# A change to a kernel

A Trainium2 kernel in raw Bass. Each change is traced through the code before it is run; then its result is given, and at the end why.

## The inputs

From the reference program:

~~~python
D_MODEL = 1024
BATCH = 1
SEQ = 1024
DEPTH = 2
N_HEADS = D_MODEL // 128
QK_NOPE_DIM = 64
QK_ROPE_DIM = 32
QK_HEAD_DIM = QK_NOPE_DIM + QK_ROPE_DIM
V_HEAD_DIM = 64
ATTN_WIDTH = N_HEADS * V_HEAD_DIM
Q_LORA_RANK = D_MODEL // 4
KV_LORA_RANK = D_MODEL // 4
ROPE_THETA = 10000.0
Q_BLOCK = 128
FOURIER_WIDTH = D_MODEL // 2
FOURIER_GROUP_DIM = 128
N_FOURIER_GROUPS = FOURIER_WIDTH // FOURIER_GROUP_DIM
N_BRANCHES = 2
NORM_EPS = 1e-6
IN_WIDTH = (Q_LORA_RANK + KV_LORA_RANK + QK_ROPE_DIM + ATTN_WIDTH
            + 2 * FOURIER_WIDTH + N_BRANCHES * D_MODEL)
DEPTH_2 = 1
D_MIX = D_MODEL
ATT_HEADS = 8
ATT_HEAD_DIM = 64
ATT_WIDTH = ATT_HEADS * ATT_HEAD_DIM
KV_LATENT = 128
IDX_HEADS = 8
IDX_DIM = 32
TOPK_MAX = 256
SSM_WIDTH = D_MIX - ATT_WIDTH
GROUP_CH = 16
N_GROUPS = SSM_WIDTH // GROUP_CH
STATE = 64
DT_MIN = 0.001
DT_MAX = 0.1
LN_EPS = 1e-5
RMS_EPS = 1e-6
DEEPNORM_ALPHA = (2 * DEPTH_2) ** 0.25
DEEPNORM_BETA = (8 * DEPTH_2) ** -0.25
def setup_inputs(seed=0):
    out = dict(first_inputs(seed))
    for name, value in second_inputs(seed + 1).items():
        if name != "x":
            out[name + "_2"] = value
    return out
def setup_inputs(seed=0):
    import zlib
    import numpy as np
    out = dict(_drawn_inputs(seed))
    spreads = {}
    factors = {'norm_g': 4.479,
     'q_latent_g': 8.0,
     'kv_latent_g': 8.0,
     'w_uq': 3.597,
     'w_ukv': 3.25,
     'q_head_g': 8.0,
     'k_head_g': 8.0,
     'w_attn_proj': 3.245,
     'b_merge': 8.0,
     'kv_norm_g_2': 8.0,
     'w_uk_2': 3.288,
     'w_uv_2': 2.678,
     'log_dt_2': 64.0,
     'a_re_2': 64.0,
     'a_im_2': 64.0,
     'b_re_2': 64.0,
     'b_im_2': 64.0,
     'c_re_2': 64.0,
     'c_im_2': 64.0,
     'b_glu_2': 64.0,
     'ln_b_2': 5.699}
    for name, (base, spread) in spreads.items():
        noise = np.random.default_rng([zlib.crc32(name.encode()), seed]).standard_normal(out[name].shape)
        drawn = base * np.exp(spread * noise) if base else spread * noise
        out[name] = __import__('jax').numpy.asarray(drawn.astype(out[name].dtype))
    for name, factor in factors.items():
        out[name] = (out[name] * factor).astype(out[name].dtype)
    return out
~~~

## The kernel

This version passes the check below. Parts that the changes do not touch are left out, as marked.

~~~python
from contextlib import ExitStack
import numpy as np
import concourse.bass as bass
from concourse import mybir
ALU = mybir.AluOpType
ACT = mybir.ActivationFunctionType
AX = mybir.AxisListType
F32 = mybir.dt.float32
F32R = mybir.dt.float32r
P = 128
S = 1024
D = 1024
NT = S // P
KD = D // P
L = 2
H = 8
QL = KVL = 256
NOPE, ROPE, VD = 64, 32, 64
QK = NOPE + ROPE
HR = ROPE // 2
AW = H * VD
FW = 512
FG = FW // P
# ... lines 24 to 29 left out
UNITS = H * NT
N_ROWS = KD + 4 + 2 * KD
ROUND = [1 + 2 * NT, 2 * NT, 8, NT, 4 * NT, NT + 1, 8, 0, 8, 8, 8 * KD, 2 * NT]
FIXED = [UNITS // 2, 0, UNITS // 2, 0, UNITS + 1, UNITS + 1, H + 1, 4 * H - 2]
CHUNKS = [(3, "c"), (1, "u"), (2, "up"), (1, "dft"), (1, "zf"), (1, "za")]
CHUNKS += [(4, f"gate{m}") for m in range(KD)] + [(1, "out0"), (1, "out1")]
W_SLOTS = 2
C_COLS = QL + KVL + ROPE
# ... lines 38 to 42 left out
CH, NG, NST = 16, 32, 64
# ... lines 44 to 46 left out
NPAIR = NG // 2
HP = NPAIR // 4
# ... lines 49 to 53 left out
NIDX = C2_GA - C2_C
# ... lines 55 to 62 left out
SEARCHED = (7, 6, 5)
SEARCH_STEPS = 32
START = [("x", 0)] + [s for t in range(NT - 1) for s in (("x", t + 1), ("c", t))] + [("c", NT - 1)]
X_FIRST = 2
C_PIECES = {(0, 0): 1, (0, 4): 2, (0, 7): 3, (1, 0): 4, (1, 4): 5}
# ... lines 68 to 80 stand in the diff
def y_parts(m):
    return [(0, 8)] if m < 3 else [(0, 2), (m, 8)] if m < 7 else [(7, 8)]
def y_back(m):
    return 2 * max(0, m - 2) + 2 * (m == 7)
class Banks:
    def __init__(self, full, free):
        self.full, self.free = full, free
        self.n = [1] * 8
    def count(self, b):
        return self.n[b]
    def take(self, b):
        self.n[b] += 1
        return self.n[b] - 1
    def skip(self, n):
        for i in range(n):
            self.n[i % 8] += 1
class Steps:
    def __init__(self, eng, sem):
        self.eng, self.sem, self.n = eng, sem, 0
# ... lines 100 to 107 left out
def build(nc, a, out):
    with ExitStack() as ctx:
        def sb(name, shape, dt=F32):
            return ctx.enter_context(nc.sbuf_tensor(name, shape, dt))
        def sb2(name, rounded, shape):
            with nc.sbuf_tensor(name, shape, F32) as plain:
                pass
            return plain, sb(rounded, shape, F32R)
        def sem(name):
            return ctx.enter_context(nc.semaphore(name))
        PS = ctx.enter_context(nc.psum_tensor("PS", [P, 8, 512], F32))
        hT, hHi = sb2("hT", "hHi", [P, KD, S])
        R0, uHi = sb2("R0", "uHi", [P, 8, 1024])
        R1, hLo = sb2("R1", "hLo", [P, 8, 1024])
        R2a, R2aR = sb2("R2a", "R2aR", [P, 4, 1024])
        R2b, R2bR = sb2("R2b", "R2bR", [P, 4, 1024])
        R3a, R3aR = sb2("R3a", "R3aR", [P, 4, 1024])
        R3b, R3bR = sb2("R3b", "R3bR", [P, 4, 1024])
        W, WR = sb2("W", "WR", [P, W_SLOTS, KD * C_COLS])
# ... lines 127 to 133 stand in the diff
        rows = rows_cos[:, 0:P]
        cosT = rows_cos[:, P:2 * P].rearrange("p (t c) -> p t c", t=NT)
        sinT = sb("sinT", [P, NT, HR])
        eps = sb("eps", [P, 1])
        pT = sb("pT", [P, N_ROWS])
        gq = sb("gq", [P, QK])
        gk = sb("gk", [P, QK])
        ssx = sb("ssx", [P, NT])
        rsx = sb("rsx", [P, NT])
        ssc = sb("ssc", [P, 2 * NT])
        ssh = sb("ssh", [P, 2, NT, H])
        rsh = sb("rsh", [P, 2, NT, H])
        kpe = sb("kpe", [P, NT, ROPE])
        kro = sb("kro", [P, NT, ROPE])
        rt, rtR = sb2("rt", "rtR", [P, 4, NT, HR])
        rtp = sb("rtp", [P, 4, NT, HR])
        negm = sb("negm", [P, UNITS])
        sums = sb("sums", [P, 2 * UNITS])
        rsum, rinv = sums[:, 0:UNITS], sums[:, UNITS:2 * UNITS]
        mark = sb("mark", [P, 1])
        epsl = sb("epsl", [P, 1])
# ... lines 155 to 158 left out
        uT = R3a
        once = R3b
        cHi, cLo = R2aR, R2bR
        fold = R3a[:, :, :].rearrange("p g (e s) -> p g e s", e=4)
        V = R2a[:, :, :].rearrange("p a b -> p (a b)").rearrange("p (j c) -> p j c", j=NT)
        fT = R3b
        odd = R3a[:, 0:2, :].rearrange("p a b -> p (a b)").rearrange("p (g s) -> p g s", g=FG)
        v_mid = R3a[0:1, 2, 0:512]
        r0 = R0[:, :, :].rearrange("p a b -> p (a b)")
        r1 = R1[:, :, :].rearrange("p a b -> p (a b)")
        q_tok = r0[:, 0:NT * H * QK].rearrange("p (t c) -> p t c", t=NT)
        stage = r0[:, NT * H * QK:NT * H * QK + 2 * NT * P].rearrange("p (s t c) -> p s t c", s=2, t=NT)
        tmp = r0[:, NT * H * QK:NT * H * QK + 1024].rearrange("p (i c) -> p i c", i=2)
        k_tok = r1[:, 0:4096].rearrange("p (t h c) -> p t h c", t=NT, h=H)
        v_tok = r1[:, 4096:8192].rearrange("p (t h c) -> p t h c", t=NT, h=H)
        r2a = R2a[:, :, :].rearrange("p a b -> p (a b)")
        Pb = [R2b[:, 0, :], R2b[:, 1, :]]
        PT = [R2b[:, 2, :], R2b[:, 3, :]]
# ... lines 177 to 182 stand in the diff
        mT = R0
        yLo = [R2aR[:, k, :] for k in range(4)] + [R3bR[:, k, :] for k in range(4)]
        yHi = [R3aR[:, 2 + j, :] if j < 2 else uHi[:, j, :] for j in range(8)]
        hTmp = [uHi[:, k, :] for k in range(KD)]
        uwHi = [R3bR[:, 2 - 2 * i, :].rearrange("p (k c) -> p k c", k=8) for i in range(2)]
# ... lines 188 to 191 left out
        cw_q7 = rtR[:, :, :, :].rearrange("p a b c -> p (a b c)")[:, 0:QL + ROPE].unsqueeze(1)
        cw_kv = cw[:, 4096 - KD * KVL:4096].rearrange("p (k c) -> p k c", k=KD)
        cwLo = WR[:, 0, :].rearrange("p (k c) -> p k c", k=KD)
        cwRaw = W[:, 0, :].rearrange("p (k c) -> p k c", k=KD)
        junk = rtp[:, :, :, :].rearrange("p a b c -> p (a b c)")
        wqHi = WR[:, 1, 0:2 * H * QK].rearrange("p (k c) -> p k c", k=2)
        wkvHi = WR[:, 1, 2304:4352].rearrange("p (k c) -> p k c", k=2)
# ... lines 199 to 208 left out
        sg = R3a[:, :, :].rearrange("p a b -> p (a b)").rearrange("p (i c) -> p i c", c=512)
        def flat(t):
            return t[:, :, :].rearrange("p a b -> p (a b)")
        r3a, r3b, r2b, hTf = flat(R3a), flat(R3b), flat(R2b), flat(hT)
# ... lines 213 to 240 left out
            m = 4 * (i % 2) + i // 2
            return w[:, 1, 0:4096].rearrange("p (k c) -> p k c", k=4)[:, :, m * P:(m + 1) * P]
        prow = r3b[:, 3328:3712].rearrange("p (i c) -> p i c", i=3)
        lrow = r3b[0:NPAIR, 3712:3714]
        drow = r3b[0:NG, 3716:3716 + CH]
# ... lines 246 to 252 stand in the diff
        apow = kpe[:, :, :].rearrange("p a b -> p (a b)").rearrange("p (i q j) -> p i q j", i=2, q=NPAIR)
        def part(t, lo, f, n=1024):
            return t[:, lo + n * (f % 2):lo + n * (f % 2) + n]
        G = [part(r3b, 0, f).rearrange("p (i q j c) -> p i q j c", i=2, q=HP, j=CL) for f in range(2)]
        st_ = [part(r3b, 0, f).rearrange("p (i q c) -> p i q c", i=2, q=HP) for f in range(2)]
# ... lines 258 to 271 left out
        qT2 = R3a
        wuk = r2b[:, 3072:3584]
        wukT = CT.rearrange("p i q c -> p (i q c)").rearrange("p (m c) -> p m c", m=4)
# ... lines 275 to 283 left out
        ki4Hi = flat(R3bR)[:, 2304:2304 + KD * 4 * ID].rearrange("p (k c) -> p k c", k=KD)
# ... lines 285 to 287 left out
        r0R, r2aR, r2bR, r3aR, r3bR = flat(uHi), flat(R2aR), flat(R2bR), flat(R3aR), flat(R3bR)
# ... lines 289 to 291 left out
        stageT = r0R[:, NT * H * QK:NT * H * QK + 2 * NT * P].rearrange("p (s t c) -> p s t c", s=2, t=NT)
# ... lines 293 to 303 left out
        full = [sem(f"bank_full{b}") for b in range(8)]
        free = [sem(f"bank_free{b}") for b in range(8)]
# ... lines 306 to 328 left out
        s_odd = sem("odd_part_copied")
        s_sq = sem("head_squares_ready")
        s_ss = sem("head_sums_ready")
        s_ssall = sem("all_head_sums_ready")
        s_hstd = sem("head_std_ready")
# ... lines 334 to 339 stand in the diff
        s_rsw = sem("sums_written")
        s_bc = sem("sums_spread")
        s_ulo = sem("h_rest_ready_for_u")
        s_uwhi = sem("u_weights_rounded")
        s_uwlo = sem("u_weights_rest_ready")
# ... lines 345 to 414 left out
        def w_tile(eng, l, i, m):
            s = loaded(eng, l, i)
            return W[:, s, 0:4096].rearrange("p (k c) -> p k c", k=8)[:, :, m * P:(m + 1) * P]
# ... lines 418 to 420 left out
        def up_weights(slot):
            return [slot[:, 0:2 * H * QK]] + [slot[:, 2 * H * QK + k * 1024:2 * H * QK + (k + 1) * 1024] for k in range(2)]
        def w_row(eng, l, i, k):
            return W[:, loaded(eng, l, i), k * 512:(k + 1) * 512]
        def unit_weights(eng, l, c):
# ... lines 426 to 428 left out
            return W[:, s, (c % 2) * 1024:(c % 2 + 1) * 1024].rearrange("p (k c) -> p k c", k=8)
        def y_weights(w, l, m, lo, hi):
            return w[:, (6 + m) % W_SLOTS, 2048 + lo * P:2048 + hi * P]
        def y_weights_hi(l, m, lo, hi):
            return WR[:, (6 + m) % W_SLOTS, 3072 + lo * P:3072 + hi * P]
# ... lines 434 to 436 left out
        def key_weights(eng):
            eng.wait_ge(w_in_slot[0], 16 * (L * W_DMAS[0] + 3))
            w = W[:, 0, 0:KD * NIDX].rearrange("p (k c) -> p k c", k=KD)[:, :, NIDX - ID:NIDX]
# ... lines 440 to 443 left out
        def _(pe):
            bk = Banks(full, free)
            pe.wait_ge(s_ident, 17)
            pe.wait_ge(s_init, 3)
            def begin(b):
                pe.wait_ge(free[b], bk.take(b))
                return PS[:, b, :]
            def turn(o, x):
                return pe.transpose(o.bitcast(F32R), x, identR[:, :])
            def weights(l, i):
                s = i % W_SLOTS
                pe.wait_ge(w_in_slot[s], 16 * (l * W_DMAS[s] + sum(n for n, _ in CHUNKS[s:i + 1:W_SLOTS])))
                return W[:, s, :]
# ... lines 457 to 479 left out
            for l in range(L):
                if l == 0:
                    rows_turn(0)
                for i, (what, t) in enumerate(START):
# ... lines 484 to 489 left out
                    for j, (lo, hi) in enumerate(((0, QL + ROPE), (QL + ROPE, C_COLS))):
# ... lines 491 to 507 left out
                for m in range(4):
# ... lines 509 to 512 left out
                    for n in range(2):
                        b = 2 * m + n
                        o = begin(b)
                        ns = slice(n * 512, (n + 1) * 512)
                        for k in range(KD):
                            if m == n == 0:
                                pe.wait_ge(s_ulo, l * KD + k + 1)
                            mm = pe.matmul(o, uwHi[m % 2][:, k, :], uHi[:, k, ns], start=(k == 0), stop=False)
                            if m == n == k == 0:
                                mm.then_inc(w_used[0], 1)
                            mm = pe.matmul(o, uwHi[m % 2][:, k, :], hLo[:, k, ns], start=False, stop=False)
                            if n == k == 0 and m > 0:
                                mm.then_inc(s_uwdone, 1)
                            mm = pe.matmul(o, uwLo[m % 2][:, k, :], uHi[:, k, ns], start=False, stop=(k == 7))
                        mm.then_inc(full[b], 1)
                wqLo = WR[:, 0, 0:2 * H * QK].rearrange("p (k c) -> p k c", k=2)
                wkvLo = WR[:, 0, 2 * H * QK:2 * H * QK + 2048].rearrange("p (k c) -> p k c", k=2)
                for i in range(4 * NT):
                    kv, t, j = i // 16, i % 16 // 2, i % 2
                    w, whi, wlo = ((4 * QK, wqHi, wqLo), (512, wkvHi, wkvLo))[kv]
# ... lines 533 to 536 left out
                    for k in range(2):
                        ch, cl = cHi[:, 2 * kv + k, t * P:(t + 1) * P], cLo[:, 2 * kv + k, t * P:(t + 1) * P]
                        cols = slice(j * w, (j + 1) * w)
# ... lines 540 to 548 left out
                for j in range(NT):
                    o = begin(j % 8)
                    e, s0 = j // 4, (j % 2) * P
                    for g in range(FG):
# ... lines 553 to 559 left out
                for g in range(FG):
                    mm = pe.matmul(o[0:1, g * P:(g + 1) * P], u_mid[:, g, 0:1], dft_d[:, 0:P], start=True, stop=True)
# ... lines 562 to 565 left out
                for g in range(FG):
                    gs = slice(g * P, (g + 1) * P)
# ... lines 568 to 580 left out
                def qk_turn(h, i):
                    pe.wait_ge(s_stage, l * 2 * H + 2 * h + i // 2 + 1)
                    b = turn_bank(h, i)
# ... lines 584 to 590 left out
                def scores(u):
                    h, t = u // NT, u % NT
                    b = 2 * (u % 2)
                    if u < 2:
                        pe.wait_ge(free[b + 1], bk.count(b + 1))
                    begin(b)
                    if t == 0:
                        for i in range(4):
# ... lines 599 to 608 stand in the diff
                    for j in range(2):
                        o = begin(4 + j)
                        for k in range(4):
                            c = 4 * j + k
                            mm = turn(o[:, k * P:(k + 1) * P], PbT[u % 2][:, c * P:(c + 1) * P])
                        mm.then_inc(full[4 + j], 1)
                    pt_count.append((bk.count(4), bk.count(5)))
                def pv_pair(u):
# ... lines 617 to 621 left out
                    at_ = slice((t // 2) * P, (t // 2 + 1) * P)
                    for k in range(NT):
                        for e in range(2):
                            mm = pe.matmul(PS[e * VD:(e + 1) * VD, 6, at_], v_tok[:, k, h, :],
# ... lines 626 to 643 left out
                def unit(c, n, o, last_used=None, part=range(KD)):
                    ns = slice(n * 512, (n + 1) * 512)
                    if n == part[0] == 0:
                        pe.wait_ge(s_wlo, l * N_SPLIT + c + 1)
                    for k in part:
# ... lines 649 to 653 left out
                        hi = hTmp[k][:, ns] if early else hHi[:, k, ns]
# ... lines 655 to 657 left out
                        mm = pe.matmul(o, wHi[c % 2][:, k, :], hLo[:, k, ns], start=False, stop=False)
# ... lines 659 to 675 left out
                for m in range(KD):
# ... lines 677 to 688 left out
                    for br in range(2, 4):
                        for n in range(2):
                            b = 4 * n + br
                            o = begin(b)
                            ns = slice(n * 512, (n + 1) * 512)
                            x = [oT, fT][br - 2]
                            for k in range(4):
                                j = 4 * (br - 2) + k
                                if m <= Y_LAST[j]:
                                    wh = y_weights_hi(l, m, j, j + 1)
                                    mm = pe.matmul(o, wh, yHi[j][:, ns], start=(k == 0), stop=False)
                                    if (br, n, k) == (2, 0, 0):
                                        mm.then_inc(s_wdone, 1)
                                    pe.matmul(o, wh, yLo[j][:, ns], start=False, stop=False)
                                    mm = pe.matmul(o, y_weights(WR, l, m, j, j + 1), yHi[j][:, ns],
                                                   start=False, stop=(k == 3))
                                else:
                                    mm = pe.matmul(o, g[:, 16 + j, :], x[:, k, ns], start=(k == 0), stop=(k == 3))
# ... lines 707 to 709 left out
                for k in range(KD):
                    pe.wait_ge(s_olo, l * 2 * KD + k + 1)
                    pe.wait_ge(s_min, l * KD + k + 1)
                    for t in range(NT):
                        o = begin(t) if k == 0 else PS[:, t, :]
                        ts_ = slice(t * P, (t + 1) * P)
                        mm = pe.matmul(o, mHi[:, k, ts_], woHi[l][k], start=(k == 0), stop=False)
                        if t == k == 0:
                            mm.then_inc(w_used[1], 1)
                        mm = pe.matmul(o, mLo[:, k, ts_], woHi[l][k], start=False, stop=False)
                        if t == 0 and k > 0:
                            mm.then_inc(s_oused, 1)
                        mm = pe.matmul(o, mHi[:, k, ts_], woLo[l][k], start=False, stop=(k == 7))
# ... lines 723 to 725 left out
                for t in range(NT):
# ... lines 727 to 732 left out
                    ts_ = slice(t * P, (t + 1) * P)
                    for k in range(KD):
                        if t == 0:
                            pe.wait_ge(s_olo, l * 2 * KD + KD + k + 1)
                        mm = pe.matmul(o, mHi[:, k, ts_], woHi[l][KD + k], start=(k == 0), stop=False)
# ... lines 738 to 741 left out
                        mm = pe.matmul(o, mLo[:, k, ts_], woHi[l][KD + k], start=False, stop=False)
                        if t == k == 0:
                            mm.then_inc(s_oused, 1)
                        mm = pe.matmul(o, mHi[:, k, ts_], woLo[l][KD + k], start=False, stop=(k == 7))
                    mm.then_inc(full[t], 1)
                    if l == L - 1 and t == 1:
# ... lines 748 to 750 left out
                        for i in range(3):
                            pe.transpose(o[:, i * NPAIR:(i + 1) * NPAIR], prow[0:NPAIR, i, :],
                                         ident[0:NPAIR, 0:NPAIR])
# ... lines 754 to 760 left out
            def weights2(i):
                sl = i % W_SLOTS
                pe.wait_ge(w_in_slot[sl], 16 * (L * W_DMAS[sl] + i // W_SLOTS + (3 if sl == 0 else 1)))
                return W[:, sl, :]
# ... lines 765 to 768 left out
            for m, n, b in IDX_GROUPS:
# ... lines 770 to 772 left out
                for k in range(KD):
                    hi, lo = (qiHi[m][:, k, :], idx_weights(WR, m)[:, k, :]) if m < 2 else (ki4Hi[:, k, :], ki4Lo[:, k, :])
# ... lines 775 to 808 left out
            def s5_kernel(f):
# ... lines 810 to 821 left out
                for k in range(HP):
                    qq = f * HP + k
                    for lo, hi in ((0, CH), (CH, P)):
                        for j, (ct, ca) in enumerate(((CT[:, 0, qq, :], ca_re[p]), (CT[:, 1, qq, :], ca_ni[p]))):
                            for i in range(2):
                                r_ = slice(NST * i, NST * i + NST)
                                c = ct[r_] if lo == 0 else ca[r_, k, 0:CL - 1, :]
                                mm = pe.matmul(PS[0:CH, 2 + i, k * P + lo:k * P + hi], Bb[r_, j, qq, :], c,
# ... lines 830 to 845 left out
            def s5_outputs(f):
# ... lines 847 to 855 left out
                for k in range(HP):
                    for j, ca in enumerate((ca_re[p], ca_ni[p])):
                        for i in range(2):
                            r_ = slice(NST * i, NST * i + NST)
                            mm = pe.matmul(PS[:, 6 + i, k * P:(k + 1) * P], X[p][r_, j, k, :], ca[r_, k, :, :],
# ... lines 861 to 867 left out
            def index_scores(i):
                t, m, n = BATCHES[i]
                w = batch_width(t, n)
                ts_, ks_ = slice(t * P, (t + 1) * P), slice(n * 512, n * 512 + w)
                for j in range(4):
                    begin(j)
                for e, (x, y) in enumerate(((qi_hi, ki_hi), (qi_hi, ki_lo), (qi_lo, ki_hi))):
                    for j in range(4):
                        r_ = slice(ID * j, ID * (j + 1))
                        mm = pe.matmul(PS[:, j, 0:w], x[r_, m, ts_], y[r_, ks_], start=(e == 0), stop=(e == 2))
# ... lines 878 to 881 left out
            for i in range(len(BATCHES)):
                index_scores(i)
                for q in u_steps(i):
                    j, k = q // KD, q % KD
                    o = begin(4 + j % 4) if k == 0 else PS[:, 4 + j % 4, :]
# ... lines 887 to 937 left out
            for m in range(4):
                pe.wait_ge(s2_gwlo, 2 * m + 2)
                for n in range(2):
                    ns = slice(n * 512, (n + 1) * 512)
                    for br in range(2):
                        b = (4 * m + 2 * n + br) % 8
                        o = begin(b)
                        hi, lo = gluHi[(2 * m + br) % 4], glu_weights(WR, 2 * m + br)
                        for k in range(4):
                            mm = pe.matmul(o, hi[:, k, :], y2Hi[:, k, ns], start=(k == 0), stop=False)
                            if m == n == br == k == 0:
                                mm.then_inc(w_used[0], 1)
                            pe.matmul(o, hi[:, k, :], y2Lo[:, k, ns], start=False, stop=False)
                            mm = pe.matmul(o, lo[:, k, :], y2Hi[:, k, ns], start=False, stop=(k == 3))
# ... lines 952 to 962 left out
            for h in range(H):
                for n in range(2):
# ... lines 965 to 967 left out
                    marks["ql", h, n] = bk.count(b)
                    r_ = slice(VD * (h % 2), VD * (h % 2) + VD)
# ... lines 970 to 973 left out
            def scores2(u):
# ... lines 975 to 982 left out
                for n in range((w + 511) // 512):
                    mm = pe.matmul(PS[:, b + n, 0:min(512, w - 512 * n)], qlT[:, h, t * P:(t + 1) * P],
# ... lines 985 to 1022 left out
            def out_half(t, n, half):
# ... lines 1024 to 1027 left out
                wo = k_of(weights2(6 + n)) if t == half == 0 else k_of(W[:, n, :])
                o = begin(6 + n) if half == 0 else PS[:, 6 + n, :]
# ... lines 1030 to 1051 left out
            last = slice((NT - 1) * P, NT * P)
            def last_ssm(n, k0):
                o = begin(n) if k0 == 4 else PS[:, n, :]
                for k in (k0, k0 + 1):
                    pe.matmul(o, mix[:, k, last], k_of(W[:, n, :])[:, k, :], start=(k == 4), stop=False)
            def last_att(n):
                for k in range(4):
                    mm = pe.matmul(PS[:, n, :], mix[:, k, last], k_of(W[:, n, :])[:, k, :], start=False, stop=(k == 3))
# ... lines 1060 to 1071 left out
        def _(sp):
            sp.dma_start(identP[:, :], a["c_ident"]).then_inc(s_ident, 16)
            def tables_in():
                sp.dma_start(dft_d[:, :], a["c_dft_d"]).then_inc(s_const, 16)
                sp.dma_start(cosT[:, :, :], a["c_cos"].rearrange("(t p) c -> p t c", p=P)).then_inc(s_const, 16)
                sp.dma_start(sinT[:, :, :], a["c_sin"].rearrange("(t p) c -> p t c", p=P)).then_inc(s_const, 16)
            def parameters(l):
                for dst, name, n in [(0, "norm_g", KD), (KD, "q_latent_g", 2), (KD + 2, "kv_latent_g", 2)]:
                    sp.dma_start(rows[dst:dst + n, :], a[name][l].rearrange("(k p) -> k p", p=P)).then_inc(s_par, 16)
                sp.dma_start(rows[KD + 4:N_ROWS, :],
                             a["b_merge"][l].rearrange("b (k p) -> (b k) p", p=P)).then_inc(s_par, 16)
            def gains(l):
                sp.dma_start(gq[:, :], a["q_head_g"][l].partition_broadcast(P)).then_inc(s_gain, 16)
                sp.dma_start(gk[:, :], a["k_head_g"][l].partition_broadcast(P)).then_inc(s_gain, 16)
            def chunk(l, i):
# ... lines 1087 to 1091 left out
                sp.wait_ge(w_used[s], takes)
                slot = W[:, s, 0:4096]
                k512 = slot.rearrange("p (k c) -> p k c", k=8)
                def load(dst, src):
                    sp.dma_start(dst, src).then_inc(w_in_slot[s], 16)
                def win(c0, w=512):
                    return a["w_in"][l, :, c0:c0 + w].rearrange("(k p) c -> p k c", p=P)
                if name == "c":
                    c = W[:, s, :].rearrange("p (k c) -> p k c", k=8)
# ... lines 1101 to 1105 left out
                elif name == "up":
                    load(slot[:, 0:2 * H * QK].rearrange("p (k c) -> p k c", k=2),
                         a["w_uq"][l].rearrange("(k p) c -> p k c", p=P))
                    load(slot[:, 2 * H * QK:2 * H * QK + 2048].rearrange("p (k c) -> p k c", k=2),
                         a["w_ukv"][l].rearrange("(k p) c -> p k c", p=P))
                elif name == "dft":
                    load(W[:, s, 0:KD * DF].rearrange("p (k c) -> p k c", k=8),
# ... lines 1113 to 1119 left out
                    g = slot[:, 0:24 * P].rearrange("p (k c) -> p k c", c=P)
                    load(g[:, 0:8, :], win(C_GA + m, P))
                    load(g[:, 8:16, :], win(C_GF + m, P))
                    load(g[:, 16:20, :], a["w_attn_proj"][l, :, m:m + P].rearrange("(k p) c -> p k c", p=P))
                    load(g[:, 20:24, :], a["w_fourier_proj"][l, :, m:m + P].rearrange("(k p) c -> p k c", p=P))
# ... lines 1125 to 1130 stand in the diff
                chunk(l, 0)
                if l == 0:
                    for t in range(X_FIRST, NT):
                        sp.dma_start(x1[:, t, :], a["x"][0, t * P:(t + 1) * P, :]).then_inc(s_xin[t], 16)
                    gains(0)
                    tables_in()
                chunk(l, 1)
                for t in range(NT):
                    sp.wait_ge(s_xin[t], 16)
                sp.wait_ge(s_xnew, l + 1)
# ... lines 1141 to 1146 stand in the diff
                sp.dma_start(rsums.rearrange("h (t p) -> (h t) p", p=P), rsT).then_inc(s_rsw, 16)
                sp.wait_ge(s_rsw, 16 * l + 16)
                for h in range(H):
                    r_ = slice(VD * (h % 2), VD * (h % 2) + VD)
                    sp.dma_start(sums_bc[r_, h // 2, :], rsums[h].partition_broadcast(VD)).then_inc(s_bc, 16)
# ... lines 1152 to 1156 left out
                sp.wait_ge(s_xsave, l * 16 + 16)
                sp.dma_start(x1[:, :, :], xres.rearrange("(t p) d -> p t d", p=P)).then_inc(s_xback, 16)
            def small(dst, src, q):
                sp.dma_start(dst, src).then_inc(q, 16)
            def load2(i, srcs):
                sl = i % W_SLOTS
                sp.wait_ge(w_used[sl], 1 + L * W_TAKES[sl] + i // W_SLOTS)
                for dst, src in srcs(W[:, sl, 0:4096]):
                    sp.dma_start(dst, src).then_inc(w_in_slot[sl], 16)
# ... lines 1166 to 1168 left out
            def idx_cols(slot):
                dst = slot[:, 0:KD * NIDX].rearrange("p (k c) -> p k c", k=KD)
                parts, at_ = [], 0
                for c0, w in ((0, KVC), (KVC + IH * ID + ID, IH), (KVC, IH * ID + ID)):
                    parts.append((dst[:, :, at_:at_ + w], a["w_in_2"][0, :, C2_C + c0:C2_C + c0 + w]
                                  .rearrange("(k p) c -> p k c", p=P)))
                    at_ += w
# ... lines 1176 to 1178 left out
            for i, n in enumerate(["a_re_2", "a_im_2"]):
                small(prow[0:NPAIR, 1 + i, :], a[n][0].rearrange("(q h) p -> q (h p)", h=2), s2_rows)
# ... lines 1181 to 1184 left out
            for i, n in enumerate(["c_re_2", "c_im_2"]):
# ... lines 1186 to 1188 left out
            for i, n in enumerate(["b_re_2", "b_im_2"]):
                small(Braw[:, i], a[n][0].rearrange("(q h) p c -> (h p) q c", h=2), s2_par)
            load2(1, cols(C2_U, SW))
            for t in range(NT):
                sp.wait_ge(free[t], marks["out", L - 1, t])
                small(xres[t * P:(t + 1) * P, :], x1[:, t, :], s_xin[t])
            load2(2, cols(C2_GA, AW))
            for f in range(4):
                if f == 2:
                    load2(3, cols(C2_GS, SW))
                if f >= 2:
                    sp.wait_ge(full[7], marks["y", f - 2])
                sp.wait_ge(s2_K, f + 1)
                for j in range(CL):
                    sp.dma_start(TT[f % 2][j * CH:(j + 1) * CH, :, j * CH:P], K16[f % 2][:, :, 0:(CL - j) * CH]
# ... lines 1204 to 1207 left out
            sp.wait_ge(full[7], marks["y", 3])
# ... lines 1209 to 1213 left out
            sp.wait_ge(full[0], marks["qlat"])
            small(lng, a["ln_g_2"][0].partition_broadcast(P), s2_ln)
            small(lnb, a["ln_b_2"][0].partition_broadcast(P), s2_ln)
            for t in range(NT):
                sp.wait_ge(s_xin[t], 32)
            for t in range(NT):
                if t >= 2:
                    sp.wait_ge(s2_od[t % 2], 16 * (t // 2))
                small(xt[t % 2], xres[t * P:(t + 1) * P, :], s2_xt[t % 2])
                if t >= 1:
                    sp.wait_ge(s2_o, t)
                    small(out[0, (t - 1) * P:t * P, :], xt[(t - 1) % 2], s2_od[(t - 1) % 2])
            for n in range(2):
                sp.wait_ge(s2_o, NT + n)
                ns = slice(n * 512, (n + 1) * 512)
                small(out[0, (NT - 1) * P:, ns], xt[(NT - 1) % 2][:, ns], s2_od[(NT - 1) % 2])
            for i in range(2):
                sp.wait_ge(s2_od[i], 16 * (NT // 2 + i))
        @block.scalar
        def _(act):
            bk = Banks(full, free)
# ... lines 1235 to 1240 left out
            def arrive(b):
                act.wait_ge(full[b], bk.take(b) + 1)
                return PS[:, b, :]
            for l in range(L):
# ... lines 1245 to 1250 left out
                def round_tile(t, b):
                    for x in b:
                        act.wait_ge(free[x], bk.count(x))
                    ts_ = slice(t * P, (t + 1) * P)
                    act.activation(uHi[:, :, ts_], hT[:, :, ts_], ACT.Copy).then_inc(s_xhi, 1)
# ... lines 1256 to 1259 left out
                def round_up_weights():
                    s = loaded(act, l, 2)
                    act.wait_ge(s_uwlo, l * 4 + 4)
                    for raw, hi in zip(up_weights(W[:, s, :]), (WR[:, 1, 0:2 * H * QK], wkvHi[:, 0, :], wkvHi[:, 1, :])):
# ... lines 1264 to 1272 left out
                for i, (what, t) in enumerate(START):
# ... lines 1274 to 1315 left out
                for i in range(4 * NT):
# ... lines 1317 to 1320 left out
                    if kv:
                        act.activation(tmp[:, i % 2, 0:4 * NOPE].rearrange("p (h c) -> p h c", h=4),
                                       o.rearrange("p (h c) -> p h c", h=4)[:, :, 0:NOPE], ACT.Square
                                       ).then_inc(s_sq, 1)
                        continue
                    sq = act.activation(tmp[:, i % 2, 0:4 * QK], o[:, 0:4 * QK], ACT.Square)
                    sq.then_inc(s_sq, 1)
                    if j == 0:
                        act.activation(q_tok[:, t, 0:4 * QK], o[:, 0:4 * QK], ACT.Copy).then_inc(free[i % 8], 1)
# ... lines 1330 to 1333 left out
                act.activation(rsh[:, :, :, :], ssh[:, :, :, :], ACT.Sqrt, bias=eps[:, :], scale=1.0 / QK
# ... lines 1335 to 1337 left out
                for g in range(FG):
# ... lines 1339 to 1343 left out
                def qk_copy(h, i):
                    o = arrive(turn_bank(h, i))
                    dst = qkT[h % 2][i // 2]
                    act.activation(dst[:, (i % 2) * 512:(i % 2 + 1) * 512], o, ACT.Copy
# ... lines 1348 to 1360 left out
                for u in range(UNITS + 1):
# ... lines 1362 to 1368 left out
                    if u < UNITS:
# ... lines 1370 to 1372 left out
                        act.activation(Pb[u % 2], PS[:, b:b + 2, :].rearrange("p a c -> p (a c)"), ACT.Exp,
# ... lines 1374 to 1412 left out
                for m in range(KD):
                    loaded(act, l, 6 + m)
                    act.activation(y_weights_hi(l, m, 0, 8), y_weights(W, l, m, 0, 8), ACT.Copy).then_inc(s_ywhi, 1)
# ... lines 1416 to 1446 left out
                bk.skip(ROUND[11])
            def flat_bank(b, lo, hi):
                return PS[:, b:b + 2, :].rearrange("p a c -> p (a c)")[:, lo:hi]
# ... lines 1450 to 1456 left out
            for m in range(2):
                act.activation(qiHi[m], idx_weights(W, m), ACT.Copy).then_inc(s2_ihi, 1)
# ... lines 1459 to 1471 left out
            for m, n, b in IDX_EVICT:
                ns = slice(n * 512, (n + 1) * 512)
# ... lines 1474 to 1476 left out
                act.activation(qi_hi[:, m, ns] if m < 2 else ki_hi[:, ns], o, ACT.Copy).then_inc(s2_qk, 1)
# ... lines 1478 to 1485 left out
            for i, b in enumerate((7, 0)):
                o = arrive(b).rearrange("p (q h c) -> p q h c", q=NPAIR, h=2)
                act.activation(CT[0:NST, i], o[0:NST, :, 0, :], ACT.Copy, scale=1.0 - 2 * i)
                act.activation(CT[NST:P, i], o[NST:P, :, 1, :], ACT.Copy, scale=1.0 - 2 * i).then_inc(free[b], 1)
# ... lines 1490 to 1527 left out
            for i, (t, m, n) in enumerate(BATCHES):
# ... lines 1529 to 1593 left out
            def glu_round(i):
                act.activation(gluHi[i % 4], glu_weights(W, i), ACT.Copy).then_inc(s2_gwhi, 1)
# ... lines 1596 to 1679 left out
        def _(dve):
# ... lines 1681 to 1686 left out
            dve.memset(u_mid[:, :, :], 0.0).then_inc(s_init, 1)
# ... lines 1688 to 1708 left out
            def tile_rest(l, t):
                dve.wait_ge(s_xhi, l * NT + t + 1)
                ts_ = slice(t * P, (t + 1) * P)
# ... lines 1712 to 1842 left out
            for l in range(L):
# ... lines 1844 to 1921 left out
                for i in range(4 * NT):
# ... lines 1923 to 1934 left out
                    if kv:
                        dve.tensor_copy(v_tok[:, t, h0:h0 + 4, :], o4[:, :, NOPE:]).then_inc(free[b], 1)
                    elif j == 1:
                        dve.tensor_copy(q_tok[:, t, 4 * QK:8 * QK], o[:, 0:4 * QK]).then_inc(free[b], 1)
# ... lines 1939 to 1959 left out
                for g in range(FG):
                    bk.take(g)
                    bk.take(4 + g)
                    dve.wait_ge(s_odd, l * FG + g + 1)
# ... lines 1964 to 1969 left out
                def head_out(h):
# ... lines 1971 to 1973 left out
                    dst = oT[VD * (h % 2):VD * (h % 2) + VD, h // 2, :].rearrange("p (a e c) -> p e a c", e=2, c=P)
                    dve.tensor_copy(dst[:, 0], o[0:VD, :].rearrange("p (a c) -> p a c", c=P))
                    dve.tensor_copy(dst[:, 1], o[VD:P, :].rearrange("p (a c) -> p a c", c=P)).then_inc(free[6], 1)
                def qk_rest(h, i):
                    b = turn_bank(h, i)
                    o = arrive(b)
                    at_ = slice((i % 2) * 512, (i % 2 + 1) * 512)
                    dve.wait_ge(s_qkT, l * 4 * H + 4 * h + i + 1)
                    dve.tensor_tensor(qkT_lo[h % 2][i // 2][:, at_], o,
                                      qkT[h % 2][i // 2][:, at_].bitcast(F32), ALU.subtract).then_inc(free[b], 1)
# ... lines 1984 to 1990 left out
                for u in range(UNITS + 1):
# ... lines 1992 to 2000 left out
                    if u >= 1:
                        if u % 2 == 1:
                            arrive(5)
                            bk.take(4)
                            dve.tensor_copy(PT[0][:, 0:512], PS[:, 4, :]).then_inc(free[4], 1)
                            dve.tensor_copy(PT[0][:, 512:1024], PS[:, 5, :]).then_inc(free[5], 1)
# ... lines 2007 to 2048 left out
                def whole(j, n):
                    ns = slice(n * 512, (n + 1) * 512)
# ... lines 2051 to 2105 left out
                for t in range(NT):
                    add_out(1, t)
                    if l == L - 1:
                        if t == 0:
                            dve.wait_ge(s2_rows, 16 * 7)
                            dve.tensor_copy(prow[0:NPAIR, 0, :].rearrange("q (h p) -> q h p", h=2),
                                            lrow.unsqueeze(2).broadcast_to([NPAIR, 2, NST])).then_inc(s2_ld, 1)
# ... lines 2113 to 2170 left out
            for i, (m, n, b) in enumerate(IDX_EVICT):
                ns = slice(n * 512, (n + 1) * 512)
# ... lines 2173 to 2190 left out
            for i, (t, m, n) in enumerate(BATCHES):
                w = batch_width(t, n)
                for j in range(4):
# ... lines 2194 to 2196 left out
                    src, dst = rl[r % 4][:, 0:w], sel[t][:, n * 512:n * 512 + w]
                    wt = wtok[:, t, 4 * m + j:4 * m + j + 1]
                    if m == j == 0:
                        dve.tensor_scalar(dst, src, wt, None, ALU.mult).then_inc(s2_acc, 1)
# ... lines 2201 to 2308 left out
            for h in range(H):
                b = (2 + 2 * h) % 8
                dve.wait_ge(full[b], marks["ql", h, 1])
# ... lines 2312 to 2422 left out
        def _(pool):
# ... lines 2424 to 2428 left out
            for l in range(L):
# ... lines 2430 to 2439 left out
                pool.tensor_copy(u_mid[:, :, 0:1], once[:, :, QF:QF + 1]).then_inc(s_fold, 1)
# ... lines 2441 to 2522 left out
            def skip(f):
                p = f % 2
                if f >= 1:
                    pool.wait_ge(s2_K, f)
                pool.wait_ge(free[3], marks["kernel", f])
                gs = slice(2 * HP * f, 2 * HP * (f + 1))
                st.link(pool.tensor_tensor(dtmp, ident[0:CH, 0:CH].unsqueeze(1).broadcast_to([CH, 2 * HP, CH]),
                                           DT[:, gs].unsqueeze(2).broadcast_to([CH, 2 * HP, CH]), ALU.mult))
                add(K16[p][:, :, 0:CH], K16[p][:, :, 0:CH], dtmp).then_inc(s2_K, 1)
# ... lines 2532 to 2687 left out
~~~

## The check

Each version is built for the chip and then run in the instruction-level simulator with its race detector on. The run must end, and the outputs must be finite and agree with the reference within bounds. A version can fail by a data race, a semaphore race, a deadlock, NaN or inf, wrong values, a read of memory that it has not written, or a refusal by the build. The simulator fills memory that was never written with NaN and refuses most reads of bytes that still belong to an earlier tile.

## Change 1, to the kernel above

~~~diff
--- before.py
+++ after.py
@@ -68,13 +68,16 @@
 def start_banks(i):
     return (1 + 2 * i) % 8, (2 + 2 * i) % 8
 def qk_steps(h):
-    return [1, 2, 3, 5] if h == 1 else [NT * (h - 1) + n for n in (-1, 1, 3, 5)]
+    return [1, 2, 3, 4] if h == 1 else [NT * (h - 1) + n for n in (-1, 1, 2, 3)]
 QK_TURNS = {u: (h, i) for h in range(1, H) for i, u in enumerate(qk_steps(h))}
 H_ROUND = {50: (0, 1), 52: (2, 3), 54: (4, 5), 56: (6,), 58: (7,)}
 H_REST = {56: 0, 58: 1, 60: 2, 62: 3}
 X1_BANK = [0, 2, 4, 0, 2, 4, 6, 0]
 IDX_GROUPS = [(0, 0, 2), (1, 0, 4), (2, 0, 6), (2, 1, 7), (0, 1, 3), (1, 1, 5)]
 IDX_EVICT = [(2, 0, 6), (2, 1, 7), (0, 0, 2), (1, 0, 4), (0, 1, 3), (1, 1, 5)]
+MOVES = 15
+def c_rows(h, n):
+    return slice(64 * (h % 2) + 32 * n, 64 * (h % 2) + 32 * n + 32)
 def turn_bank(h, i):
     return 4 + i if h == 0 else 7
 Y_LAST = [6, 6, 2, 3, 4, 5, 6, 7]
@@ -127,7 +130,9 @@
         identP, identR = sb2("ident", "identR", [P, P])
         ident = identR[:, :].bitcast(F32)
         dft_d = sb("dft_d", [P, 2 * P])
-        u_mid = sb("u_mid", [P, FG, P])
+        u_mid, kC = sb2("u_mid", "k_rope_rest", [P, FG * P])
+        u_mid = u_mid[:, :].rearrange("p (g c) -> p g c", g=FG)
+        kC_in = u_mid.rearrange("p g c -> p (g c)")
         with nc.sbuf_tensor("signs", [P, S], mybir.dt.int8) as signs:
             pass
         rows_cos = sb("rows_cos", [P, 2 * P])
@@ -177,6 +182,10 @@
         qkT = [[R3aR[:, i, :], R3aR[:, 2 + i, :]] for i in range(2)]
         qk_lo = WR[:, 1, 0:4096].rearrange("p (i s) -> p i s", i=4)
         qkT_lo = [[qk_lo[:, i, :], qk_lo[:, 2 + i, :]] for i in range(2)]
+        qC = [x.rearrange("p a b c -> p (a b c)") for x in (rtR[:, :, :, :],)] + [WR[:, i, 4096:4352] for i in range(2)]
+        qC_in = [x.rearrange("p a b c -> p (a b c)") for x in (rt[:, :, :, :],)] + [W[:, i, 4096:4352] for i in range(2)]
+        qk_hi_in = [R3a[:, i, :] for i in range(4)]
+        qk_lo_in = W[:, 1, 0:4096].rearrange("p (i s) -> p i s", i=4)
         oT = R2a
         rsT = rows[UNITS:P, :]
         sums_bc = R3a
@@ -246,7 +255,7 @@
         craw = r3b[:, 0:1024].rearrange("p (i c) -> p i c", i=8)
         lam = r3b[:, 1024:1072].rearrange("p (i q) -> p i q", i=3)
         scr = r3b[:, 1088:1088 + 40 * NPAIR].rearrange("p (i q) -> p i q", i=40)
-        CT = flat(u_mid).rearrange("p (i q c) -> p i q c", i=2, q=NPAIR)
+        CT = u_mid.rearrange("p g c -> p (g c)").rearrange("p (i q c) -> p i q c", i=2, q=NPAIR)
         Bb = rt[:, :, :, :].rearrange("p a b c -> p (a b c)").rearrange("p (i q c) -> p i q c", i=2, q=NPAIR)
         Braw = r3b[:, 1728:2240].rearrange("p (i q c) -> p i q c", i=2, q=NPAIR)
         s5c = gk[:, 0:3 * NPAIR].rearrange("p (i q) -> p i q", i=3)
@@ -334,6 +343,7 @@
         s_hrs = sem("head_rstd_ready")
         s_stage = sem("qk_staged")
         s_qkT = sem("qkT_rounded")
+        s_moved = sem("qk_rows_moved")
         s_nm = sem("neg_max_ready")
         s_o = sem("head_output_ready")
         s_rsT = sem("sums_turned")
@@ -599,10 +609,24 @@
                             if h == 0 or i == 3:
                                 pe.wait_ge(free[4 + i], bk.count(4 + i))
                     (qh, kh), (ql, kl) = qkT[h % 2], qkT_lo[h % 2]
-                    for n in range(2):
-                        for i, (x, y) in enumerate(((qh, kh), (qh, kl), (ql, kh))):
-                            mm = pe.matmul(PS[:, b + n, :], x[:, t * P:(t + 1) * P],
-                                           y[:, n * 512:(n + 1) * 512], start=(i == 0), stop=(i == 2))
+                    ts_ = slice(t * P, (t + 1) * P)
+                    if h == 0:
+                        for n in range(2):
+                            for i, (x, y) in enumerate(((qh, kh), (qh, kl), (ql, kh))):
+                                mm = pe.matmul(PS[:, b + n, :], x[:, ts_],
+                                               y[:, n * 512:(n + 1) * 512], start=(i == 0), stop=(i == 2))
+                    else:
+                        if t == 0:
+                            pe.wait_ge(s_moved, 16 * MOVES * (l * (H - 1) + h))
+                        for i, (x, y) in enumerate(((qh, kh), (ql, kl))):
+                            for n in range(2):
+                                pe.matmul(PS[:, b + n, :], x[:, ts_], y[:, n * 512:(n + 1) * 512],
+                                          start=(i == 0), stop=False)
+                        q_rope = qC[max(0, t // 2 - 1)]
+                        at_ = slice(t % 4 * P, (t % 4 + 1) * P) if t < 4 else slice(t % 2 * P, (t % 2 + 1) * P)
+                        for n in range(2):
+                            r = c_rows(h, n)
+                            mm = pe.matmul(PS[:, b + n, :], q_rope[r, at_], kC[r, :], start=False, stop=True)
                     mm.then_inc(full[b], 1)
                 def p_turn(u):
                     pe.wait_ge(free[2 * (u % 2)], bk.count(2 * (u % 2)))
@@ -1125,6 +1149,32 @@
                 else:
                     n0 = 512 * int(name[3])
                     load(k512, a["w_out"][l, :, n0:n0 + 512].rearrange("(k p) c -> p k c", p=P))
+            bk = Banks(full, free)
+            def move_rows(l, h):
+                qh, kh = qk_hi_in[h % 2], qk_hi_in[2 + h % 2]
+                ql, kl = qk_lo_in[:, h % 2, :], qk_lo_in[:, 2 + h % 2, :]
+                moved = MOVES * (l * (H - 1) + h - 1)
+                bk.take(7)
+                bk.take(7)
+                sp.wait_ge(free[7], bk.count(7))
+                sp.dma_start(qh[QK:P, :], ql[NOPE:QK, :]).then_inc(s_moved, 16)
+                for n in range(2):
+                    r = c_rows(h, n)
+                    sp.dma_start(qC_in[0][r, :], qh[NOPE:QK, 0:512]).then_inc(s_moved, 16)
+                    sp.dma_start(qC_in[1][r, :], qh[NOPE:QK, 512:768]).then_inc(s_moved, 16)
+                    sp.dma_start(qC_in[2][r, :], qh[NOPE:QK, 768:1024]).then_inc(s_moved, 16)
+                sp.wait_ge(s_moved, 16 * (moved + 7))
+                sp.dma_start(ql[NOPE:P, :], ql[0:NOPE, :]).then_inc(s_moved, 16)
+                sp.wait_ge(s_moved, 16 * (moved + 8))
+                sp.dma_start(ql[0:NOPE, :], qh[0:NOPE, :]).then_inc(s_moved, 16)
+                for n in range(2):
+                    ns = slice(512 * n, 512 * n + 512)
+                    bk.take(7)
+                    sp.wait_ge(free[7], bk.count(7))
+                    sp.dma_start(kh[QK:P, ns], kh[NOPE:QK, ns]).then_inc(s_moved, 16)
+                    sp.dma_start(kC_in[c_rows(h, n), :], kl[NOPE:QK, ns]).then_inc(s_moved, 16)
+                    sp.wait_ge(s_moved, 16 * (moved + 11 + 3 * n))
+                    sp.dma_start(kl[NOPE:P, ns], kh[0:NOPE, ns]).then_inc(s_moved, 16)
             sp.wait_ge(s_init, 3)
             parameters(0)
             for l in range(L):
@@ -1141,6 +1191,15 @@
                 sp.dma_start(xres.rearrange("(t p) d -> p t d", p=P), x1[:, :, :]).then_inc(s_xsave, 16)
                 for i in range(2, 5):
                     chunk(l, i)
+                for n in ROUND[:7]:
+                    bk.skip(n)
+                bk.take(turn_bank(0, 3))
+                for h in range(1, H):
+                    move_rows(l, h)
+                for b, n in enumerate(FIXED):
+                    bk.n[b] += n - (4 * (H - 1) + 1 if b == 7 else 0)
+                for n in ROUND[7:]:
+                    bk.skip(n)
                 sp.wait_ge(s_o, l + 1)
                 chunk(l, 5)
                 sp.wait_ge(s_rsT, l + 1)
~~~

### Trace

1. The diff, hunk by hunk.
 - `qk_steps`: turns of head h move from offsets -1,1,3,5 to -1,1,2,3 (head 1: 1,2,3,4), bank 7. `MOVES` and `c_rows` are added.
 - `u_mid` becomes an `sb2` pair with `kC`, 512 fp32 columns; `kC_in` is its plain view.
 - `qC` and `qC_in`: 512 columns of `rt`, plus columns 4096:4352 of both W slots. `qk_hi_in` and `qk_lo_in` are plain views.
 - `CT` is rewritten over the new `u_mid`.
 - Semaphore `s_moved` is added.
 - PE `scores`: for h >= 1, three products become two of K=128 and one of K=32.
 - SP: `move_rows`, with its own `Banks` counter.
 - SP: calls for h = 1..7 between `chunk(l, 4)` and the wait on `s_o`.

2. Algebra. After the moves:
 - qh = [q_hi 0:96; q_lo rope] and kh = [k_hi 0:96; k_hi rope];
 - ql = [q_hi nope; q_lo nope] and kl = [k_lo nope; k_hi nope].

 Product one gives hi·hi plus lo·hi on rope. Product two gives hi·lo and lo·hi on nope. `q_rope` with `kC` gives hi·lo on rope. That is the old sum, with no term twice. Full-width copies into `dst` and `qkT_lo` rewrite the rows for each new head, and the moves overwrite every padding row that matters. Head 0 keeps the old form. The values agree.

3. Indices. `q_rope = qC[max(0, t // 2 - 1)]`: t = 0..3 give 0, t = 4,5 give 1, t = 6,7 give 2. `at_` is t%4*128 in the 512-wide piece and t%2*128 in the 256-wide ones. The sources are columns 0:512, 512:768 and 768:1024 of qh, so t = 6 reads column 0 of piece 2, original column 768. A slot is KD*C_COLS = 8*544 = 4352 columns, so 4096:4352 fits. `kC` rows for n hold kl[64:96, 512n:512n+512]. All match.

4. Are single copies of `qC` and `kC` overwritten while the previous head reads them? Head 2's moves start after its turn at step 9, while head 1 (units 8..15) is being scored. `c_rows` uses 64*(h%2): head 1 has rows 64..127, head 2 rows 0..63. Head 3 returns to 64..127 after its second turn, at step 17. Head 1's last unit is 15, and PE completes matmuls in program order. `sp.wait_ge(free[7], bk.count(7))` needs DVE's eviction of that later turn. The parity rows and this wait close the question.

5. `s_moved` arithmetic. The DMAs are 1 + 6 + 1 + 1 + 2*3 = 15, equal to `MOVES`. The first wait, moved+7, comes with 7 issued. The wait at moved+8 has 8 issued. For n = 0, number 9 and then 10 and 11 are out when moved+11 is awaited; number 12 follows. For n = 1, 13 and 14 are out at the wait for moved+14, then 15. Every wait asks for the whole total issued so far, so partial DMA increments cannot satisfy it. The Trainium skill's page on DMA states that only the full count means landed data.
 PE waits for 240*(7l+h): 240 for layer 0 head 1, 1680 for head 7, 1920 for layer 1 head 1. Can head 2's DMAs reach the 240? They need the turn at step 9, behind PE's own wait for unit 8. No.

6. Hazards inside `move_rows`. DMA 1 reads ql[64:96] into qh[96:128]; DMAs 2..7 read qh[64:96]. ql[64:128] <- ql[0:64] waits for moved+7. ql[0:64] <- qh[0:64] waits for moved+8. In the k half, kh[96:128] <- kh[64:96] and kC <- kl[64:96] precede kl[64:128] <- kh[0:64], which waits for both. While n = 0 moves, ACT and DVE write only the other 512 columns. No unordered pair.

7. Are both hi and lo ready when SP starts? `qk_rest` waits on `s_qkT`, reads the bank and hi, writes lo and then increments `free[b]`. ACT's hi copy is therefore ordered through DVE. SP takes bank 7 twice for i = 0,1 and once before each k half, matching `i // 2` and `(i % 2) * 512`.

8. SP's counter. `ROUND[:7]` comes before the units, as `ROUND[7]` is 0. `take(turn_bank(0, 3))` covers head 0's bank-7 turn. 28 further takes cover heads 1..7. `FIXED[7]` is 4*8-2 = 30; 30-29 = 1 is added afterwards. One further use of bank 7 thus remains in the phase. Its line is left out. Did it precede a turn, SP's wait would be one low. Other FIXED entries decompose as expected (bank 6: eight outputs plus one head-0 turn), and a sums turn, `rsT`, must follow all units. The printed lines do not contradict that placement, but do not prove it.

9. Deadlock? Head h's turns finish at step 8(h-1)+3, or 4 for head 1; the wait in `scores` comes for unit 8h. SP's prior work is chunks 2, 3 and 4; zf uses slot 0, whose earlier user is the up weights, spent before attention. SP does not wait on `s_o` until all moves are issued. Could the earlier k turns precede staging? PE waits on `s_stage`; the stager's lines are left out. Head 1's k turn at step 3 was already adjacent to its q turn at 2, so adjacent turns work mechanically there. For heads 2..7 no printed wait forms a cycle.

10. Other owners of the borrowed bytes.
 - `u_mid`: the printed matmul reads only `u_mid[:, g, 0:1]`, before the units. Pool rewrites that column each layer before use. Leftover `kC` values in columns 1..127 are not read in printed code. `CT` is written after the layers.
 - Slot 1 tail: `wkvHi` ends at 4352 and is read in the up loop, before the bank-7 turns SP waits for.
 - Slot 0 tail: chunk c only; zf, za and gates use at most 4096 columns. The next `chunk(l, 0)` waits on `w_used`.
 - `rt`: scratch with a partner `rtp`; `cw_q7` serves the start and `Bb` the second block. Whether per-head staging writes `rt` during the units lies in omitted DVE or Pool lines. That would damage `qC[0]`; nothing printed shows it.

11. Legality. `index_scores` already uses 32-row fp32r operands through start partition 96. `qC` and `kC` share their start row r. Each K=32 matmul pair goes to banks b and b+1, so the two row tiles never share a bank, as the Trainium skill's PSUM page requires. Each bank's group has one start (i = 0) and stop on its last matmul. Writing by DMA through the fp32 view and reading as fp32r is the form `identP`/`identR` has, and the values were already rounded. The sources are SBUF, never PSUM. SBUF does not grow: 512 columns before and after.

12. Write-after-read on the qkT slots: ACT's copy for head h+2 follows PE's scores of head h, which waited on `s_moved`, so no DMA of head h is outstanding. The first turn's offset, -1, is unchanged; the k turns move earlier, to +2 and +3, still past head h's last unit.

13. Weighing: no printed line gives a fault. The riskiest new access is the DMA into `qC_in[0]` and `kC_in` during the previous head's scoring, closed by `c_rows` parity and `sp.wait_ge(free[7], bk.count(7))`. The remaining risks are unseen uses of `rt` and the staging order. The forecast is a pass.

Verdict before the run: it passes the check (chance of passing: 77 in 100).

### Result

The version read memory that it had not written, or went out of bounds.

~~~text
RuntimeError: Attempt to read data for sbuf tensor W (id: 20) accessed memory that's potentially conflicting with
  - WR (line 114, 
~~~

## Trying a fix

The message refuses a read named `W` of bytes that conflict with `WR`; line 114 is the `return` inside `sb`, where `WR` is allocated, and the rest is cut. `sb2` gives both names the same bytes. `qk_rest` writes the low parts through `qkT_lo`, a view of `WR`, and the first DMA in `move_rows` then reads them as `ql[NOPE:QK, :]` from `qk_lo_in`, a view of `W`. The line of the change that defines `qk_lo_in` sets it off. `qk_hi_in` makes the same slip over `R3a`, and `qC_in` and `kC_in` are written under plain names but read by PE under rounded ones. A repair must keep each exchange under one name. Bitcasting the rounded views to F32 does so at the definitions and avoids the casting DMA that an F32R destination would need.

~~~diff
--- before.py
+++ after.py
@@ -133,5 +133,5 @@
         u_mid, kC = sb2("u_mid", "k_rope_rest", [P, FG * P])
         u_mid = u_mid[:, :].rearrange("p (g c) -> p g c", g=FG)
-        kC_in = u_mid.rearrange("p g c -> p (g c)")
+        kC_in = kC[:, :].bitcast(F32)
         with nc.sbuf_tensor("signs", [P, S], mybir.dt.int8) as signs:
             pass
@@ -184,7 +184,7 @@
         qkT_lo = [[qk_lo[:, i, :], qk_lo[:, 2 + i, :]] for i in range(2)]
         qC = [x.rearrange("p a b c -> p (a b c)") for x in (rtR[:, :, :, :],)] + [WR[:, i, 4096:4352] for i in range(2)]
-        qC_in = [x.rearrange("p a b c -> p (a b c)") for x in (rt[:, :, :, :],)] + [W[:, i, 4096:4352] for i in range(2)]
-        qk_hi_in = [R3a[:, i, :] for i in range(4)]
-        qk_lo_in = W[:, 1, 0:4096].rearrange("p (i s) -> p i s", i=4)
+        qC_in = [x.bitcast(F32) for x in qC]
+        qk_hi_in = [R3aR[:, i, :].bitcast(F32) for i in range(4)]
+        qk_lo_in = qk_lo.bitcast(F32)
         oT = R2a
         rsT = rows[UNITS:P, :]
~~~

Every source and destination in `move_rows` now belongs to the rounded tensor that ACT, DVE and PE use, while both DMA sides stay F32, so the refused read is gone. Addresses, counts and space are unchanged. The new risks are a build that objects to F32 DMA writes into tensors read as F32R, and a left-out read of `u_mid` columns that `kC` now owns. Unseen uses of `rt` and the bank 7 count could also surface. A pass is somewhat likelier than not. Chance of passing: 62 in 100.

The patched version passed the check.

The pass bears out the forecast: F32 bitcasts of the rounded tensors are accepted, and neither `rt`, `u_mid` nor the bank 7 count brought another fault. Addresses, values and waits are as before, so the patch only quiets the check while the program does the same; it was not run on a chip. It gives up nothing of the change. The `qC_in`, `kC_in` and `qk_hi_in` hunks were not tested alone.

## Why change 1 failed

The stated check refuses most reads of bytes that still belong to an earlier tile. The message shows that this covers two names for the same bytes, and together with the passing patch it supports the reading that a write under one name makes the bytes that tensor's. Before the change these lines were protected because `qk_rest` and PE both used the rounded views. On a chip a view's name does not exist, so by the code only the checker objects (not run).

The trace in hindsight. Step 11 went wrong: "Writing by DMA through the fp32 view and reading as fp32r is the form `identP`/`identR` has". That was assumed from the names. `pe.wait_ge(s_ident, 17)` counts one increment beyond the DMA's 16, which suggests a further instruction, likely a rounding copy into `identR`, before PE uses it. The step also looked only at writes through the plain view, never at SP's reads through it.

Steps 6 and 7 ordered `qk_rest` and the move but did not ask under which name each touches the bytes. The printed code shows the form to follow: `qk_rest` reads the rounded tile as `qkT[h % 2][i // 2][:, at_].bitcast(F32)`, not through `R3a`, and `ident` is `identR[:, :].bitcast(F32)`. Setting `qkT_lo` beside `qk_lo_in` would have exposed the read. Step 13's "no printed line gives a fault" is therefore false too. The 15 moves, the waits and the slices in steps 3 and 5 hold, and the patched version keeps them.

To carry over. When a change adds a second view of aliased tensors, name for each new read the tensor that last wrote those bytes. If it differs from the tensor being read, this simulator refuses most such reads however well the accesses are ordered; a bitcast of the writer's own tensor avoids that.
